# A change to a kernel

A Trainium2 kernel in raw Bass. Each change is traced through the code before it is run; then its result is given, and at the end why.

## The inputs

From the reference program:

~~~python
D_MODEL = 1024
BATCH = 1
SEQ = 1024
DEPTH = 1
CTX_LEN = 256
GRID_W = 64
N_MOD = 6
EPS = 1e-6
GLA_HEADS = 4
GLA_DK = 64
GLA_DV = 128
GLA_LR = 16
GLA_TAU = 16.0
GLA_CHUNK = 64
ML_HEADS = 4
ML_DH = 128
ML_CHUNK = 64
CONV_K = 3
N_GROUPS = 4
EXP_PER_GROUP = 8
N_EXPERTS = N_GROUPS * EXP_PER_GROUP
TOP_K = 2
D_EXPERT = 512
MOE_BLOCK = 128
GLA_QK_W = GLA_HEADS * GLA_DK
GLA_V_W = GLA_HEADS * GLA_DV
ML_W = ML_HEADS * ML_DH
MIX_W = GLA_V_W + ML_W
IN_SPLITS = (GLA_QK_W, GLA_QK_W, GLA_V_W, GLA_V_W, 2 * GLA_LR, 2 * ML_W, ML_W, ML_W, 2 * ML_HEADS, 2 * ML_HEADS)
IN_W = sum(IN_SPLITS)
D_MIX = 1024
HG_HEADS = 4
HG_KDIM = 128
HG_VDIM = 128
HG_WIDTH = HG_HEADS * HG_VDIM
HG_CHUNK = 64
SW_HEADS = 4
SW_HDIM = 64
SW_WIDTH = SW_HEADS * SW_HDIM
SW_PATTERNS = ((128, 1), (512, 4), (2048, 16))
SW_BLOCK = 128
RK_HEADS = 4
RK_HDIM = 64
RK_WIDTH = RK_HEADS * RK_HDIM
RK_DECAY_LORA = 64
RK_AAA_LORA = 64
RK_MV_LORA = 32
RK_GATE_LORA = 128
RK_GN_EPS = 64e-5
D_FF = 2816
def setup_inputs(seed=0):
    out = dict(first_inputs(seed))
    for name, value in second_inputs(seed + 1).items():
        if name != "x":
            out[name + "_2"] = value
    return out
def setup_inputs(seed=0):
    import zlib
    import numpy as np
    out = dict(_drawn_inputs(seed))
    spreads = {}
    factors = {'ml_conv_b': 8.0,
     'ml_i_b': 32.304,
     'ml_norm_g': 3.135,
     'router_group_b': 3.39,
     'router_expert_b': 4.132,
     'norm_mix_g_2': 3.732,
     'norm_ffn_g_2': 14.378,
     'norm_ple_g_2': 200.0,
     'final_norm_g_2': 22.097,
     'hgrn_gnorm_g_2': 25.276,
     'rwkv_w2_2': 8.0,
     'rwkv_a0_2': 4.74,
     'rwkv_a2_2': 4.954,
     'rwkv_k_k_2': 17.669,
     'rwkv_k_a_2': 3.34,
     'rwkv_ln_w_2': 200.0,
     'rwkv_ln_b_2': 200.0,
     'ffn_conv_b_2': 14.155,
     'ple_gate_2': 22.36,
     'p_2': 8.0,
     'ple_proj_2': 8.0}
    for name, (base, spread) in spreads.items():
        noise = np.random.default_rng([zlib.crc32(name.encode()), seed]).standard_normal(out[name].shape)
        drawn = base * np.exp(spread * noise) if base else spread * noise
        out[name] = jnp.asarray(drawn.astype(out[name].dtype))
    for name, factor in factors.items():
        out[name] = (out[name] * factor).astype(out[name].dtype)
    return out
~~~

## The kernel

This version passes the check below. Parts that the changes do not touch are left out, as marked.

~~~python
from contextlib import ExitStack, contextmanager
from dataclasses import dataclass
import math
import numpy as np
import concourse.bass as bass
from concourse import mybir
F32 = mybir.dt.float32
I32 = mybir.dt.int32
F32R = mybir.dt.float32r
ALU = mybir.AluOpType
ACT = mybir.ActivationFunctionType
AX = mybir.AxisListType
P = 128
D = 1024
KT = D // P
T = 1024
NCTX = 256
TALL = NCTX + T
TSCAN = TALL + NCTX
NCH = TALL // P
# ... lines 21 to 24 left out
NE, EPG, NG, DE = 32, 8, 4, 512
BR = 64
NBLK = 2 * T // BR + NE
# ... lines 28 to 57 left out
    mult = one((dist >= 0) & (dist <= 128)) + one((dist >= 0) & (dist % 4 == 0) & (dist <= 512)) \
# ... lines 59 to 61 left out
    last = levels + ("ident", "mean1024", "eps")
# ... lines 63 to 72 left out
    def __init__(self, eng, sem, base=0, n=0):
        self.eng, self.sem, self.base, self.n = eng, sem, base, n
# ... lines 75 to 81 left out
class Core:
    def __init__(self, nc, A, const_at, const, wide, out, stack):
        self.nc, self.A, self.out, self.stack = nc, A, out, stack
# ... lines 85 to 87 left out
    def sb(self, name, shape, dt=F32, stack=None, fill=True, packed=0):
        on = stack or self.stack
        tensor = on.enter_context(self.nc.sbuf_tensor(name, shape, dt))
        odd = -(math.prod(shape[1:]) + packed) % 64
        if odd and fill:
            on.enter_context(self.nc.sbuf_tensor(name + "_fill", [shape[0], odd], dt))
        return tensor
    def ps(self, name, shape, stack, dt=F32):
        return stack.enter_context(self.nc.psum_tensor(name + "_psum", shape, dt))
# ... lines 97 to 103 left out
    def sem(self, name):
        self.held.append(self.nc.alloc_semaphore(name))
        return self.held[-1]
    def dram(self, name, shape, dt=F32):
        self.scratch[name] = self.nc.dram_tensor(name, shape, dt, kind="Internal").ap()
# ... lines 109 to 126 left out
    def __init__(self, K, st, g, NR, homes=None):
        self.K, self.g, self.NR, self.NW = K, g, NR, 512
# ... lines 129 to 137 left out
        self.s_bias, self.s_mm, self.s_ev, self.s_t, self.s_col = (K.sem(f"{name}_{x}") for x in ("bias", "mm", "biased", "turned", "cols"))
# ... lines 139 to 179 left out
    K.const = K.sb("const", [P, K.const_dram.shape[1]], fill=False)
    K.vec_tiles = -(-sum(n for _, n in VECS) // P)
    K.cols = K.sb("cols", [P, K.vec_tiles * P])
    K.modcols = K.sb("modcols", [P, 64])
    K.col_at, at = {}, 0
    for name, n in VECS:
        K.col_at[name] = at
        at += n
def stage_enter(K):
    nc, A = K.nc, K.A
    total = sum(n for _, n in VECS)
    ntile, last = K.vec_tiles, total % P
# ... lines 192 to 196 left out
    with K.stage() as st:
        rows = [K.sb(f"vec_rows{i}", [P, P], stack=st) for i in range(ntile)]
# ... lines 199 to 204 left out
        pt = [K.ps(f"turn_ps{i}", [P, 2, BANK], st) for i in range(NB)]
        s_front, s_rest, s_rows, s_cond, s_tc, s_zero, s_sil, s_vec = (K.sem(f"enter_{x}") for x in ("const", "const_rest", "rows", "cond", "cond_turned", "zero", "silu", "vec_turned"))
        s_x = [K.sem(f"enter_x{i}") for i in range(NX)]
        s_t, s_c, s_sq, s_used, s_ln, s_rt, s_g = (K.sem(f"enter_{x}") for x in ("turned", "copied", "squares", "squares_used", "log", "rstd", "gain"))
# ... lines 209 to 332 left out
def half_norm(K, st, name, src, dst, gain, h, pm, ring=None, rstd=None):
# ... lines 334 to 338 left out
    s_sq, s_used, s_rt, s_n, s_hi, s_lo = (K.sem(f"{name}_{x}") for x in ("sq", "sq_used", "rstd", "normed", "hi", "lo"))
    to = lambda k: sq[k % NB][:] if parts else dst[:, k, :]
# ... lines 341 to 365 left out
def stage_norm(K, name, src, dst, ntok, gain, shift=None, scale=None, requests=None):
    W = min(512, ntok)
    parts = isinstance(dst, tuple)
    with K.stage() as st:
# ... lines 370 to 375 left out
        s_sq, s_used, s_rt, s_n, s_g, s_out, s_hi, s_lo = (
# ... lines 377 to 379 left out
        to = lambda h, k: tmp[k % NB][:] if parts else at(dst, h, k)
# ... lines 381 to 454 left out
def stage_gemm_f(K, name, groups, src, ntok, whole=None, residual=None, gcol=None, ctx=None, beside=None, first=None, following=None):
    npair = sum(g[1] for g in groups) // (2 * P)
    NT = ntok // BANK
    with K.stage() as st:
        U = range(2)
# ... lines 460 to 468 left out
        with K.nc.Block() as block:
            @block.sync
            def _(sp):
# ... lines 472 to 479 left out
                if following is not None:
                    raw, _, _, w = following
# ... lines 482 to 484 left out
            def _(dve):
                flat = residual[:].rearrange("p k t -> p (k t)") if residual is not None else None
                def weights(u, n):
# ... lines 488 to 514 left out
                if following is not None:
                    raw, high, low, w = following
# ... lines 517 to 541 left out
            if residual is None:
                @block.scalar
                def _(act):
                    base, stored = 0, 0
                    for w, ncol, dst, func, scale, with_ctx in groups:
                        n, ndma = (T + NCTX, 2) if with_ctx else (ntok, 1)
                        with act.Fori(0, ncol // (2 * P)) as i:
                            for u in U:
# ... lines 550 to 554 left out
                                rows = bass.ds(i * 2 * P + u * P, P)
# ... lines 556 to 564 left out
def stage_gemm_t(K, name, groups, toks, bufs=2, ready=None, outs=None):
    NB = 4
    with K.stage() as st:
# ... lines 568 to 575 left out
        stored = [0] * NB
# ... lines 577 to 628 left out
def stage_project(K, tiles):
# ... lines 630 to 632 left out
    NT, NH = len(tiles), T // BANK
# ... lines 634 to 636 left out
    with K.stage() as st:
        U = range(2)
        sb = lambda n, shape: K.sb(f"in1_{n}", shape, stack=st, fill=False)
# ... lines 640 to 652 left out
        s_up, s_gst, s_gin, s_lg, s_lb, s_la, s_lf, s_lst, s_cc, s_sum = (K.sem(f"in1_{x}") for x in ("up", "gates_stored", "gates_in", "logits", "biased", "log1p", "logdecay", "decay_stored", "columns_copied", "decay_sums"))
        s_ga, s_gv, s_gv0, s_end, s_chain, s_mp, s_mcol, s_ex, s_col, s_rows = (
# ... lines 655 to 660 left out
        end = [P - 1, 0]
# ... lines 662 to 666 left out
        with nc.Block() as block:
# ... lines 668 to 703 left out
            def _(sp):
                def weights(t):
# ... lines 706 to 785 left out
            def _(dve):
                def weights(t):
# ... lines 788 to 889 left out
            def _(act):
# ... lines 891 to 925 left out
                stored = [0, 0]
# ... lines 927 to 948 left out
def stage_values(K, name, groups, gkT, toks):
# ... lines 950 to 952 left out
    R, W, NB, NR, NC, NK = 16, 64, 4, 3, D // P, 4
# ... lines 954 to 957 left out
    with K.stage() as st:
        U = range(2)
        sb = lambda n, shape: K.sb(f"{name}_{n}", shape, stack=st)
# ... lines 961 to 964 left out
        rows = sb("key_rows", [P, NCH, P])
        pm = [K.ps(f"{name}_ps{i}", [P, BANK], st) for i in range(NB)]
        pt = K.ps(f"{name}_turn", [P, 12, P], st)
        s_w, s_o = [K.sem(f"{name}_w{i}") for i in range(NR)], [K.sem(f"{name}_o{i}") for i in range(NB)]
        s_in, s_cs = ([K.sem(f"{name}_{n}{u}") for u in U] for n in ("conv_in", "conv_stored"))
        s_z, s_wh, s_wl, s_mm, s_ev, s_tap, s_ctx, s_act, s_t, s_tc, s_ts, s_gk = (K.sem(f"{name}_{n}") for n in (
            "zero", "wh", "wl", "mm", "ev", "taps", "ctx_taps", "silu", "turned", "rows", "rows_stored", "gkeys"))
        stored = [0] * NB
        with nc.Block() as block:
# ... lines 974 to 979 left out
            def _(sp):
                def weights(g, ks):
# ... lines 982 to 988 left out
                def image(j):
# ... lines 990 to 995 left out
                    raw = mk[j * P:(j + 1) * P, NCTX:TALL] if j < NK else mq[c, :]
# ... lines 997 to 1043 left out
            def _(act):
                def weights(g):
# ... lines 1046 to 1096 left out
            def _(dve):
                def weights(g):
# ... lines 1099 to 1132 left out
def stage_gla(K):
# ... lines 1134 to 1148 left out
    with K.stage() as st:
# ... lines 1150 to 1167 left out
        arrived = lambda k: sum(loads(m) for m in range(k % NB, k + 1, NB))
# ... lines 1169 to 1350 left out
def stage_mlstm(K):
    nc = K.nc
    qk, vT, kT, rows = K.scratch["mqkF"], K.scratch["vT"], K.scratch["mkT"], K.scratch["ml_rows"]
# ... lines 1354 to 1364 left out
    with K.stage() as st:
# ... lines 1366 to 1384 left out
        arrived = lambda k: sum(loads(m) for m in range(k % NB, k + 1, NB))
# ... lines 1386 to 1389 left out
        with nc.Block() as block:
# ... lines 1391 to 1504 left out
            def _(dve):
# ... lines 1506 to 1517 left out
                for k, (j, d) in enumerate(units):
# ... lines 1519 to 1530 left out
                    end = P - 1 if d == 0 else 0
# ... lines 1532 to 1542 left out
def stage_out(K, name, w, x, tiles, gcol=None, part=None):
    NR, NF, NV, NG, AHEAD = 3, 3, 4, 3, 2
# ... lines 1545 to 1550 left out
    with K.stage() as st:
        U = range(2)
# ... lines 1553 to 1558 left out
        slot = lambda n: n if n < 3 else (n - 3) % 2
        before = lambda n: [m for m in range(n) if slot(m) == slot(n)]
# ... lines 1561 to 1568 left out
        s_wh, s_wl, s_c, s_cd, s_sq, s_mean, s_ln, s_rs, s_st, s_val, s_hi, s_lo = (K.sem(f"{name}_{n}") for n in (
# ... lines 1570 to 1576 left out
        with K.nc.Block() as block:
            @block.sync
            def _(sp):
                def weights(n):
                    if before(n):
                        sp.wait_ge(s_wl, before(n)[-1] + 1)
                    sp.dma_start(wt[slot(n)], w[:, n * P:(n + 1) * P].rearrange("(k p) n -> p k n", p=P)).then_inc(s_w[slot(n)], 16)
# ... lines 1584 to 1614 left out
            def _(act):
                def arrived(i):
                    if i in loaded:
                        n = loaded.index(i)
                        act.wait_ge(s_v[n % NV], 16 * (n // NV + 1))
# ... lines 1620 to 1639 left out
                def high(i):
# ... lines 1641 to 1644 left out
                    act.activation(x[0][:, tiles[i].k, :].bitcast(F32R), final(i), ACT.Copy).then_inc(s_hi, 1)
# ... lines 1646 to 1654 left out
            def _(pe):
# ... lines 1656 to 1674 left out
                def product(n, i, first, last):
                    k = tiles[i].k
                    for h in U:
                        t = slice(h * BANK, (h + 1) * BANK)
                        mm = matmul3(pe, pm[n % NF][:, h, :], (wh[n % NF][:, k, :], wl[n % NF][:, k, :]), (x[0][:, k, t], x[1][:, k, t]),
                                     start=first, stop=last)
                    if last:
# ... lines 1682 to 1704 left out
            def _(dve):
                def weights(n):
                    dve.wait_ge(s_w[slot(n)], 16 * (len(before(n)) + 1))
                    if n >= NF:
                        dve.wait_ge(s_o[n % NF], n // NF)
                    split(dve, wt[slot(n)], wh[n % NF][:], wl[n % NF][:], s_wh, n + 1).then_inc(s_wl, 1)
# ... lines 1711 to 1717 left out
                def finished(i):
# ... lines 1719 to 1721 left out
                    r, step = rank[i], Count(dve, s_st, 0, steps(i))
# ... lines 1723 to 1740 left out
                for n in range(NF):
                    weights(n)
# ... lines 1743 to 1749 left out
                for n in range(N):
                    if n + NF < N:
                        weights(n + NF)
# ... lines 1753 to 1766 left out
def mixer_one(K):
# ... lines 1768 to 1770 left out
    K.mixstack = K.stack.enter_context(ExitStack())
    K.csil = K.sb("cond_silu", [P, 8, 2], stack=K.mixstack, fill=False)
    K.mlcol = K.sb("ml_cols", [P, 3, 2, NCH, 4], stack=K.mixstack, fill=False)
    K.ecol = K.sb("gla_decay_cols", [P, 2 * NCH, 2, 2], stack=K.mixstack, fill=False)
    K.gains = K.sb("n1_gains", [P, 2, KT], stack=K.mixstack, packed=16 + 24 * NCH + 8 * NCH)
    with ExitStack() as norm:
        pair = lambda n, t: tuple(K.sb(f"{n}_{x}", [P, KT, t], stack=norm) for x in ("hi", "lo"))
        K.x, K.ctx = pair("hN", T), pair("ctxN", NCTX)
        rows = norm.enter_context(ExitStack())
        K.ctxF = K.sb("ctxF", [P, KT, NCTX], stack=rows)
# ... lines 1781 to 1787 left out
        stage_project(K, cols(GQ, 256, gq, ACT.Copy, 0.125, False) + cols(GK, 256, gk, ACT.Copy, 1.0, True)
                      + cols(MQK + 512, 512, mk, ACT.Copy, 1.0, True) + cols(MQK, 512, mq, ACT.Copy, 1.0, False)
                      + cols(GG, 512, ggF, ACT.Silu, 1.0, False) + cols(MO, 512, moF, ACT.Sigmoid, 1.0, False))
        rows.close()
# ... lines 1792 to 1794 left out
    K.mixF = K.sb("mixF", [P, KT, T], stack=K.mixstack)
# ... lines 1796 to 1803 left out
def stage_route(K):
    nc, A = K.nc, K.A
    xrows = K.dram("moe_x", [T, D])
    NT, NU = T // P, 2 * T // P
    NL = NG + NE
    NS, FAR = NBLK + 2, 65536.0
    with K.stage() as st:
# ... lines 1811 to 1817 stand in the diff
        oh, pre = sb("onehot", [P, NU, NE]), sb("prefix", [P, NU, NE])
        cnt, cnti = sb("count", [P, NE]), sb("count_i", [P, NE], I32)
        nb, bend, base = sb("blocks", [P, NE]), sb("blk_end", [P, NE]), sb("base", [P, NE])
        dest, desti, parti = sb("dest", [P, NU]), sb("dest_i", [P, NU], I32), sb("dest_part", [P, 2, NU], I32)
        part = sb("part", [P, 2, NU])
        low, high = sb("low", [P, NU, P]), sb("high", [P, NU, NS])
        past, owner = sb("past", [P, NS, NE]), sb("owner", [P, NS])
        far, wrap, yf, side = sb("far", [P, NS]), sb("wrap", [P, NS]), sb("slot", [P, NS]), sb("side", [P, 1])
        pt = [K.ps(f"route_turn{i}", [P, 2, BANK], st) for i in range(2)]
        pl2 = [K.ps(f"route_logits{h}", [P, BANK], st) for h in range(2)]
        pm = K.ps("route_mix", [P, BANK], st)
# ... lines 1829 to 1837 stand in the diff
        tok = lambda h: slice(64 * h, 64 * h + NL)
        with nc.Block() as block:
            @block.sync
# ... lines 1841 to 1848 stand in the diff
                    for k in range(KT):
                        mm = pe.transpose(pt[i % 2][:, k // 4, (k % 4) * P:(k % 4 + 1) * P], K.hN[:, k, i * P:(i + 1) * P], K.c("ident"))
                    mm.then_inc(s_t, 1)
                for k in range(KT):
                    for h in range(2):
                        mm = pe.matmul(pl2[h][tok(h), :], rw[:, k, :], K.hN[:, k, h * BANK:(h + 1) * BANK], start=k == 0, stop=k == KT - 1)
                mm.then_inc(s_lt, 1)
                turn(0)
                pe.wait_ge(s_lc, 2)
# ... lines 1858 to 1860 left out
                mm.then_inc(s_lg, 1)
                for i in range(1, NT):
                    if i >= 2:
                        pe.wait_ge(s_tc, i - 1)
                    turn(i)
                pe.wait_ge(s_oh, 2)
                pe.matmul(pr[:].rearrange("p u e -> p (u e)"), K.c("before"), oh[:].rearrange("p u e -> p (u e)"), start=True, stop=False)
                pe.matmul(pr[:].rearrange("p u e -> p (u e)"), K.c("ones"), pre[:].rearrange("p u e -> p (u e)"),
                          start=False, stop=True).then_inc(s_rank, 1)
                pe.matmul(pc, K.c("ones"), pre[:, NU - 1, :], start=True, stop=False)
                pe.matmul(pc, K.c("ones"), oh[:, NU - 1, :], start=False, stop=True).then_inc(s_tot, 1)
                for u in range(NU):
                    if u in (0, NU // 2):
                        pe.wait_ge(s_hot, 2 if u == 0 else 4)
                    mm = pe.matmul(pv, low[:, u, :], high[:, u, :], start=u == 0, stop=u == NU - 1)
                mm.then_inc(s_slot, 1)
            @block.scalar
            def _(act):
                act.preload_act_table_set("exp_and_others")
                act.wait_ge(s_lt, 1)
# ... lines 1881 to 1887 stand in the diff
                act.wait_ge(s_ex, 2)
                act.activation(v[:, 1, :], v[:, 1, :], ACT.Exp).then_inc(s_ex, 1)
            @block.vector
            def _(dve):
                step = Count(dve, s_step)
# ... lines 1893 to 1899 left out
                dve.wait_ge(s_lt, 1)
                dve.tensor_copy(lgt[:, 0, :], pl2[0][tok(0), :]).then_inc(s_lc, 1)
                dve.wait_ge(s_lg, 1)
# ... lines 1903 to 1914 left out
                for k in range(2):
                    o = oh[:, k * NT:(k + 1) * NT, :]
                    step(dve.tensor_reduce(v[:, k, :], em[:], AX.X, ALU.max))
                    step(dve.tensor_tensor(o, em[:], bc(v[:, k, :], NE), ALU.is_equal))
                    first_of(o, NE, o)
# ... lines 1920 to 1925 left out
                dve.sem_inc(s_oh, 2)
                dve.wait_ge(s_ex, 1)
# ... lines 1928 to 1930 left out
                dve.sem_inc(s_ex, 1)
                dve.wait_ge(s_tot, 1)
# ... lines 1933 to 1937 left out
                step(dve.tensor_tensor_scan(bend[:], K.c("ones")[:, 0:NE], nb[:], 0.0, ALU.mult, ALU.add))
                step(dve.tensor_tensor(base[:], bend[:], nb[:], ALU.subtract))
                step(dve.tensor_scalar(base[:], base[:], float(BR), None, ALU.mult))
                dve.wait_ge(s_rank, 1)
                step(dve.tensor_tensor(pre[:], pr[:], base[:].unsqueeze(1).to_broadcast([P, NU, NE]), ALU.add))
# ... lines 1943 to 1945 left out
                step(dve.tensor_scalar(parti[:, 0, :], desti[:], BR - 1, None, ALU.bitwise_and))
# ... lines 1947 to 1951 left out
                for h in range(2):
                    u = slice(h * NU // 2, (h + 1) * NU // 2)
                    for a in range(2):
                        dve.tensor_tensor(low[:, u, a * BR:(a + 1) * BR], iota[:, 0:BR].unsqueeze(1).to_broadcast([P, NU // 2, BR]),
                                          bc(lo[:, u], BR), ALU.is_equal).then_inc(s_hot, 1)
                dve.wait_ge(s_ex, 3)
                step(dve.tensor_scalar(v[:, 0, :], v[:, 1, :], 1.0, None, ALU.add))
                step(dve.reciprocal(v[:, 0, :], v[:, 0, :]))
                step(dve.tensor_tensor(K.moe_w[:, 0, :], v[:, 0, :], gsum[:], ALU.mult))
                step(dve.tensor_tensor(K.moe_w[:, 1, :], K.moe_w[:, 0, :], v[:, 1, :], ALU.mult))
                step(dve.tensor_tensor(past[:], iota[:, 0:NS].unsqueeze(2).to_broadcast([P, NS, NE]),
                                       bend[:].unsqueeze(1).to_broadcast([P, NS, NE]), ALU.is_ge))
# ... lines 1964 to 1969 stand in the diff
                step(dve.tensor_scalar(far[:], pv, 0.5, FAR, ALU.is_lt, ALU.mult))
                step(dve.scalar_tensor_tensor(yf[:], pv, -1.0, far[:], ALU.add, ALU.add))
                step(dve.tensor_scalar(wrap[:], pv, float(T) + 0.5, -float(T), ALU.is_gt, ALU.mult))
                step(dve.tensor_reduce(side[:], K.c("ident")[:, BR:P], AX.X, ALU.add))
                step(dve.tensor_scalar(far[:], yf[:], 2.0, side[:], ALU.mult, ALU.add))
                step(dve.tensor_copy(K.moe_yi[:], far[:]))
                step(dve.tensor_tensor(yf[:], yf[:], wrap[:], ALU.add))
# ... lines 1977 to 1983 stand in the diff
    eng.dma_start(dst, w).then_inc(sem, 16)
def stage_experts(K):
    nc = K.nc
    HALF = D // 2
    xrows = K.scratch["moe_x"].rearrange("t (a d) -> (t a) d", a=2)
    yb = K.dram("moe_y", [2 * T, D]).rearrange("t (a d) -> (t a) d", a=2)
    KE, FH = DE // P, DE // 2
    UP, DOWN = range(KT), range(KT, NCHUNK)
# ... lines 1992 to 2007 stand in the diff
                                        "y", "y_free", "stored"))
# ... lines 2009 to 2038 stand in the diff
                        following(i * 2 + (u + 2), u, i * 16 + 32)
            @block.gpsimd
            def _(pool):
                def gather(at):
                    pool.indirect_dma_start(xr[:], None, xrows, bass.IndirectOffsetOnAxis(ap=at, axis=0),
                                            bounds_check=2 * T - 1, oob_is_err=False).then_inc(s_x, 16)
                def scatter(at):
                    pool.indirect_dma_start(yb, bass.IndirectOffsetOnAxis(ap=at, axis=0), y[:], None,
                                            bounds_check=4 * T - 1, oob_is_err=False).then_inc(s_st, 16)
# ... lines 2048 to 2050 left out
                n = count(pool)
# ... lines 2052 to 2056 left out
                scatter(K.moe_yi[:, NBLK + 1:NBLK + 2])
                pool.wait_ge(s_t, 1)
                gather(K.moe_xi[:, 1:2])
                gated(0)
                pool.wait_ge(s_t, 2)
                gather(K.moe_xi[:, 2:3])
                with pool.Fori(0, n - 1) as i:
                    gated(i + 1)
                    pool.wait_ge(s_st, i * 16 + 16)
                    pool.sem_inc(s_yfree, 1)
                    pool.wait_ge(s_t, i + 3)
                    pool.tensor_copy(cx[:], K.moe_xi[:, bass.ds(i + 3, 1)]).then_inc(s_at, 1)
                    pool.wait_ge(s_at, i * 2 + 2)
                    pool.sem_inc(s_go, 1)
                    gather(cx[:])
                    pool.tensor_copy(cy[:], K.moe_yi[:, bass.ds(i, 1)]).then_inc(s_at, 1)
                    pool.wait_ge(s_at, i * 2 + 3)
                    pool.wait_ge(s_ye, i + 2)
                    pool.sem_inc(s_go, 1)
                    scatter(cy[:])
                pool.wait_ge(s_st, n * 16)
                pool.sem_inc(s_yfree, 1)
                pool.tensor_copy(cy[:], K.moe_yi[:, bass.ds(n - 1, 1)]).then_inc(s_at, 1)
                pool.wait_ge(s_at, n * 2)
                pool.sem_inc(s_go, 1)
                pool.wait_ge(s_ye, n + 1)
                pool.sem_inc(s_go, 1)
                scatter(cy[:])
                pool.wait_ge(s_st, n * 16 + 16)
                pool.wait_ge(s_x, n * 16 + 32)
            @block.tensor
            def _(pe):
                def turn(b):
                    pe.wait_ge(s_x, b * 16 + 16)
                    for k in range(KT // 2):
                        mm = pe.transpose(pt[:, k, :], xr[:, k * P:(k + 1) * P], K.c("ident"))
                    mm.then_inc(s_t, 1)
                def up(b, e):
                    pe.wait_ge(s_xt, b + 1)
                    for c in UP:
                        pe.wait_ge(s_have[c], e + 1)
                        f = w[:, c, :].rearrange("p (a f) -> p a f", a=2)
                        for j in U:
                            mm = pe.matmul(pu[lanes(j), :, :], xt[:, c % (KT // 2), lanes(c // (KT // 2))], f[:, :, j * FH:(j + 1) * FH],
                                           start=c == 0, stop=c == KT - 1)
                        mm.then_inc(s_used[c], 1)
                def turn_h(b):
                    pe.wait_ge(s_h, b + 1)
# ... lines 2105 to 2116 stand in the diff
                        mm.then_inc(s_used[c], 1)
                n = count(pe)
                turn(0)
                up(0, 0)
# ... lines 2121 to 2132 stand in the diff
                    act.wait_ge(s_t, b + 1)
                    act.activation(xt[:], pt[:], ACT.Copy).then_inc(s_xt, 1)
                def silu(b):
                    act.wait_ge(s_used[KT - 1], b + 1)
                    act.activation(h[:], pu[:, 0, :], ACT.Silu).then_inc(s_up, 1)
                    act.activation(hu[:], pu[:, 1, :], ACT.Copy).then_inc(s_sg, 1)
                def h_copied(b):
                    act.wait_ge(s_ht, b + 1)
                    act.activation(ht[:], ph[:], ACT.Copy).then_inc(s_htc, 1)
                def copy_out(b):
# ... lines 2143 to 2160 stand in the diff
    yb = K.scratch["moe_y"]
    NT, NB, NQ = T // P, 3, 4
    QT = T // NQ
    with K.stage() as st:
        U = range(2)
        sb = lambda n, shape: K.sb(f"comb_{n}", shape, stack=st)
        a = [[sb(f"{k}_{u}", [P, D]) for u in range(NB)] for k in range(2)]
# ... lines 2168 to 2170 left out
        pt = [K.ps(f"comb_ps{u}", [P, 2, 4, P], st) for u in U]
        means_of = [K.ps(f"comb_means{q}", [P, 2, QT], st) for q in range(NQ)]
        s_g = [[K.sem(f"comb_in{k}{u}") for u in range(NB)] for k in range(2)]
        s_m, s_w, s_t, s_h, s_gn, s_sq, s_st, s_ln, s_rt, s_x, s_hi, s_lo = (K.sem(f"comb_{n}") for n in (
# ... lines 2175 to 2177 left out
        with nc.Block() as block:
            @block.sync
            def _(sp):
                for i in range(NT):
                    if i >= NB:
                        sp.wait_ge(s_t, i - NB + 1)
# ... lines 2184 to 2189 left out
            def _(act):
                def weighted(i):
                    act.wait_ge(s_g[1][i % NB], 16 * (i // NB + 1))
                    act.activation(a[1][i % NB][:], a[1][i % NB][:], ACT.Copy, scale=K.moe_w[:, 1, i:i + 1]).then_inc(s_m, 1)
                def squares(q):
                    act.wait_ge(s_h, 2 * q + 2)
                    if q >= 2:
                        act.wait_ge(s_st, q - 1)
                    act.activation(sq[q % 2][:], cols(K.hF, q), ACT.Square).then_inc(s_sq, 1)
                def roots(q):
                    act.wait_ge(s_st, q + 1)
# ... lines 2201 to 2205 left out
                def high(q):
                    act.wait_ge(s_x, 8 * q + 8)
                    act.activation(cols(x[0], q).bitcast(F32R), tmp[q % 2][:], ACT.Copy).then_inc(s_hi, 1)
# ... lines 2209 to 2225 left out
            def _(dve):
# ... lines 2227 to 2231 left out
                def added(i):
                    dve.wait_ge(s_t, i + 1)
                    for k in range(KT):
                        h = K.hF[:, k, i * P:(i + 1) * P]
                        ins = dve.scalar_tensor_tensor(h, pt[i % 2][:, k // 4, k % 4, :], gcol[:, k:k + 1], h, ALU.mult, ALU.add)
# ... lines 2237 to 2270 left out
            def _(pe):
                def turn(i):
# ... lines 2273 to 2276 left out
                    for k in range(KT):
                        mm = pe.transpose(pt[u][:, k // 4, k % 4, :], a[0][i % NB][:, k * P:(k + 1) * P], K.c("ident"))
                    mm.then_inc(s_t, 1)
                def means(q):
# ... lines 2281 to 2288 left out
                    mm.then_inc(s_st, 1)
# ... lines 2290 to 2297 left out
def moe(K):
    mc = K.modcols
    g = lambda n: K.cols[:, K.col_at[n]:K.col_at[n] + 8]
    plan = K.mixer_norm = K.stack.enter_context(ExitStack())
# ... lines 2302 to 2309 stand in the diff
            def requests(sp, s_in):
                for n, w, b in ((slice(0, NG), "router_group_w", "router_group_b"), (slice(NG, NG + NE), "router_expert_w", "router_expert_b")):
                    sp.dma_start(K.route_w[:, :, n], K.A[w][0].rearrange("(k p) n -> p k n", p=P)).then_inc(s_in, 16)
                    sp.dma_start(K.route_b[:, n], K.A[b][0].partition_broadcast(P)).then_inc(s_in, 16)
                for c in range(NEARLY):
                    request_expert(K, sp, K.exp_raw[c], c % NCHUNK, c // NCHUNK, s_in)
                sp.wait_ge(s_in, 16 * (4 + NEARLY))
            stage_norm(K, "n2", K.hF, K.hN, T, g("norm2_g"), shift=mc[:, 24:32], scale=mc[:, 32:40], requests=requests)
            stage_route(K)
        stage_experts(K)
    x = tuple(K.sb(f"hN3_{n}", [P, KT, T], stack=K.mixer_norm) for n in ("hi", "lo"))
    K.root1 = K.sb("root1", [P, T], stack=K.mixer_norm)
    K.in2_raw = [K.sb(f"in2_w{u}", [P, KT, P], stack=K.mixer_norm) for u in range(2)]
    stage_combine(K, x, mc[:, 40:48], g("final_norm_g"), g("norm_mix_g_2"))
    return x
HQ, HF_, HI, HG, BQ, BK, BV, CIN = 0, 512, 1024, 1536, 2048, 2304, 2560, 2816
LEVELS = (1, 2, 4, 8, 16, 32, 64)
def stage_hgrn(K):
# ... lines 2328 to 2330 left out
    H, NC, NL = 4, T // P, len(LEVELS)
    NS = NL + 1
    NU = H * NC
    HALF = NC // 2
    with K.stage() as st:
        U = range(2)
        sb = lambda n, shape: K.sb(f"hg_{n}", shape, stack=st)
# ... lines 2338 to 2344 left out
        pt, psu = K.ps("hg_turn", [P, HALF, P], st), K.ps("hg_su", [P, P], st)
        s_x, s_qv, s_st = ([K.sem(f"hg_{n}{u}") for u in U] for n in ("x_in", "qv_in", "stored"))
# ... lines 2347 to 2353 left out
        with nc.Block() as block:
            @block.sync
            def _(sp):
                for h in range(H):
                    w, rows = h % 2, slice(h * P, (h + 1) * P)
                    if h >= 2:
                        sp.wait_ge(s_b, h - 1)
                    sp.dma_start(x[w][:], fF[rows, :]).then_inc(s_x[w], 16)
                    if h >= 2:
                        sp.wait_ge(s_o, NC * (h - 1))
                    sp.dma_start(q[w][:], qF[rows, :]).then_inc(s_qv[w], 16)
                    sp.dma_start(vt[w][:], vT[:, rows].rearrange("(c t) v -> t c v", t=P)).then_inc(s_qv[w], 16)
            @block.gpsimd
            def _(pool):
# ... lines 2368 to 2370 left out
                for h in range(H):
                    for n in U:
                        pool.wait_ge(s_oc, 2 * h + n + 1)
                        pool.dma_start(out[h * P:(h + 1) * P, n * BANK:(n + 1) * BANK], od[n][:]).then_inc(s_st[n], 16)
                for n in U:
                    pool.wait_ge(s_st[n], H * 16)
            @block.scalar
            def _(act):
# ... lines 2379 to 2390 left out
                def keys_turned(h, n):
# ... lines 2392 to 2394 left out
                    act.activation(keT[h % 2][:, n * HALF:(n + 1) * HALF, :], pt[:], ACT.Copy).then_inc(s_ktc, 1)
# ... lines 2396 to 2414 left out
                def copied(h, n):
                    act.wait_ge(s_o, NC * h + HALF * (n + 1))
                    if h:
                        act.wait_ge(s_st[n], 16 * h)
                    act.activation(od[n][:], po[n][:].rearrange("p c t -> p (c t)"), ACT.Copy).then_inc(s_oc, 1)
# ... lines 2420 to 2435 left out
            def _(dve):
# ... lines 2437 to 2447 left out
                def prelude(h, s):
# ... lines 2449 to 2467 left out
                    elif s == 2:
# ... lines 2469 to 2471 left out
                        last = chunks(b[:])[:, :, P - 1:P].to_broadcast([P, NC, P])
                        dve.tensor_tensor(chunks(ke[:]), last, chunks(nb[:]), ALU.add).then_inc(s_kd, 1)
# ... lines 2474 to 2562 left out
def stage_windows(K):
# ... lines 2564 to 2566 left out
    NT = T // P
# ... lines 2568 to 2570 left out
    with K.stage() as st:
        U = range(2)
# ... lines 2573 to 2580 left out
        pt = K.ps("win_t", [P, 2, BANK], st)
        po = [K.ps(f"win_out{u}", [P, BANK], st) for u in U]
        s_zero, s_qk, s_mask, s_v, s_s, s_m, s_x, s_pt, s_pc, s_o, s_r, s_n, s_ft, s_st = (K.sem(f"win_{n}") for n in (
# ... lines 2584 to 2586 left out
        with nc.Block() as block:
            @block.sync
            def _(sp):
# ... lines 2590 to 2596 left out
                for a in U:
                    sp.wait_ge(s_fc[a], 1)
                    sp.dma_start(out[a * P:(a + 1) * P, :], oF[a][:]).then_inc(s_st, 16)
# ... lines 2600 to 2688 left out
def stage_rwkv_prep(K):
    nc, A = K.nc, K.A
    cin = K.scratch["cin"]
    NC, MID = T // RK_CH, RK_CH // 2 - 1
    DECAY = -float(np.exp(-0.5))
    with K.stage() as st:
        sb = lambda n, shape: K.sb(f"rp_{n}", shape, stack=st)
        raw = [sb(f"raw_{n}", [P, T + 1]) for n in ("r", "k", "v", "ranks", "gate")]
# ... lines 2697 to 2704 left out
        s_z, s_w, s_zc, s_in, s_mix, s_low, s_z3, s_sig, s_gc, s_vec, s_kk, s_sq, s_n, s_max, s_rt, s_e, s_bp, s_used, s_out = (
# ... lines 2706 to 2831 left out
def stage_rwkv(K):
    nc = K.nc
    f, y = K.rk, K.rk_y
    HD, NT, NL = 64, T // P, 5
    LV = (2, 4, 8, 16, 32)
    with K.stage() as st:
        sb = lambda n, shape: K.sb(f"rks_{n}", shape, stack=st)
        U = range(3)
# ... lines 2840 to 2849 left out
        s_d, s_fab, s_a, s_ab, s_fk, s_kk, s_t, s_tc, s_xt, s_xi, s_w, s_m, s_xx, s_x, s_kv, s_ra, s_sx, s_sxc, s_mn, s_ms, s_up, s_S, s_z, s_yz, s_y = (
# ... lines 2851 to 3072 left out
def mixer_two(K, x):
    A = K.A
# ... lines 3075 to 3091 left out
    with ExitStack() as mixed:
        K.rk_bonus, K.rk_gate, K.rk_y = (K.sb(f"rk_{n}", [P, 2, T], stack=mixed) for n in ("bonus", "gate", "y"))
# ... lines 3094 to 3098 left out
        rows = lambda n, u: K.scratch[n][u * P:(u + 1) * P, :]
# ... lines 3100 to 3102 left out
def stage_ffn_half(K, x, actT, halo, h, gain, own=None):
    up, down = K.A["ffn_up_2"][0], K.A["ffn_down_2"][0]
    NJ = NFF // P
    tok = slice(h * BANK, (h + 1) * BANK)
    with K.stage() as st:
        U = G = range(2)
# ... lines 3109 to 3121 left out
        with ExitStack() as squares:
            ring = [K.sb(f"up{h}_sq{n}", [P, BANK], stack=squares) for n in range(4)]
# ... lines 3124 to 3130 left out
        with K.nc.Block() as block:
# ... lines 3132 to 3243 left out
            def _(dve):
                def weights(g, n):
# ... lines 3246 to 3304 left out
def stage_embed(K, x):
    nc, A = K.nc, K.A
    NP, NT, NR, NO, NH = 2, T // P, 3, 4, T // BANK
# ... lines 3308 to 3312 left out
    with K.stage() as st:
        U = range(2)
# ... lines 3315 to 3317 left out
        hN, ring = K.sb("out_normed", [P, KT, BANK], stack=st), [K.sb(f"out_sq{i}", [P, BANK], stack=st) for i in range(4)]
        rstd = [K.sb(f"out_rstd{u}", [P, BANK], stack=st) for u in U]
        pg, pp = ([K.ps(f"ple_{n}{u}", [P, BANK], st) for u in U] for n in ("g", "p"))
        pt, pn = [K.ps(f"out_turn{i}", [P, BANK], st) for i in range(NR)], K.ps("out_mean", [P, BANK], st)
# ... lines 3322 to 3324 left out
        s_p, s_t, s_hi, s_src = (K.sem(f"ple_{n}") for n in ("in", "turned", "src_hi", "src"))
# ... lines 3326 to 3331 left out
        with nc.Block() as block:
# ... lines 3333 to 3456 left out
            def _(dve):
                def weights(n):
# ... lines 3459 to 3507 left out
        K = Core(nc, A, const_at, const, wide, out, stack)
        K.hF = K.sb("hF", [P, KT, T])
# ... lines 3510 to 3513 left out
def kernel(**inputs):
# ... lines 3515 to 3519 left out
    for name, a in inputs.items():
        a = np.ascontiguousarray(a)
        if a.size:
            arrays[f"in_{name}"] = a
            A[name] = nc.dram_tensor(f"in_{name}", a.shape, mybir.dt.from_np(a.dtype), kind="ExternalInput").ap()
# ... lines 3525 to 3531 left out
~~~

## The check

Each version is built for the chip and then run in the instruction-level simulator with its race detector on. The run must end, and the outputs must be finite and agree with the reference within bounds. A version can fail by a data race, a semaphore race, a deadlock, NaN or inf, wrong values, a read of memory that it has not written, or a refusal by the build. The simulator fills memory that was never written with NaN and refuses most reads of bytes that still belong to an earlier tile.

## Change 1, to the kernel above

~~~diff
--- before.py
+++ after.py
@@ -1811,7 +1811,8 @@
         sb = lambda n, shape, dt=F32: K.sb(f"route_{n}", shape, dt, stack=st)
         rw, rb, lg = K.route_w, K.route_b, sb("logits", [P, NT, NL])
         lgt = sb("logits_t", [NL, 2, BANK])
-        trow = [sb(f"rows{i}", [P, D]) for i in range(NT)]
+        NR = 4
+        trow = [sb(f"rows{i}", [P, D]) for i in range(NR)]
         gmax, ge, gsum, idx = sb("gmax", [P, NT]), sb("gexp", [P, NT, NG]), sb("gsum", [P, NT]), sb("idx", [P, NT])
         oh4, em, cand = sb("group", [P, NT, NG]), sb("masked", [P, NT, NE]), sb("cand", [P, NT, NE])
         v = sb("top", [P, 2, NT])
@@ -1829,9 +1830,10 @@
         pl = pm[:, 0:NT * NL].rearrange("p (t n) -> p t n", n=NL)
         pc, pv = pm[:, NT * NL:NT * NL + NE], pm[:, NT * NL + NE:NT * NL + NE + NS]
         pr = K.ps("route_rank", [P, NU, NE], st)
-        s_lt, s_lc, s_lg, s_t, s_tc, s_step, s_ex, s_oh, s_rank, s_tot, s_hot, s_slot, s_st = (
+        s_st = [K.sem(f"route_stored{i}") for i in range(NR)]
+        s_lt, s_lc, s_lg, s_t, s_tc, s_step, s_ex, s_oh, s_rank, s_tot, s_hot, s_slot = (
             K.sem(f"route_{x}") for x in ("logits_t", "logits_copied", "logits", "turned", "copied", "step", "exp", "onehot", "rank",
-                                          "count", "hot", "slot", "stored"))
+                                          "count", "hot", "slot"))
         iota = K.c("iota")
         iota32 = iota[:, 0:NE]
         bc = lambda ap, n: ap.unsqueeze(2).to_broadcast([P, ap.shape[1], n])
@@ -1841,8 +1843,9 @@
             def _(sp):
                 for i in range(NT):
                     sp.wait_ge(s_tc, i + 1)
-                    sp.dma_start(xrows[i * P:(i + 1) * P, :], trow[i][:]).then_inc(s_st, 16)
-                sp.wait_ge(s_st, 16 * NT)
+                    sp.dma_start(xrows[i * P:(i + 1) * P, :], trow[i % NR][:]).then_inc(s_st[i % NR], 16)
+                for s in s_st:
+                    sp.wait_ge(s, 16 * NT // NR)
             @block.tensor
             def _(pe):
                 def turn(i):
@@ -1881,7 +1884,9 @@
                 act.activation(lgt[:, 1, :], pl2[1][tok(1), :], ACT.Copy).then_inc(s_lc, 1)
                 for i in range(NT):
                     act.wait_ge(s_t, i + 1)
-                    act.activation(trow[i][:], pt[i % 2][:].rearrange("p a b -> p (a b)"), ACT.Copy).then_inc(s_tc, 1)
+                    if i >= NR:
+                        act.wait_ge(s_st[i % NR], 16 * (i // NR))
+                    act.activation(trow[i % NR][:], pt[i % 2][:].rearrange("p a b -> p (a b)"), ACT.Copy).then_inc(s_tc, 1)
                     if i == 0:
                         act.wait_ge(s_step, 3)
                         act.activation(ge[:], ge[:], ACT.Exp).then_inc(s_ex, 1)
@@ -1964,6 +1969,8 @@
                 step(dve.tensor_reduce(owner[:], past[:], AX.X, ALU.add))
                 step(dve.tensor_scalar(owner[:], owner[:], float(NE - 1), None, ALU.min))
                 step(dve.tensor_copy(K.blk_of[:], owner[:]))
+                step(dve.tensor_scalar(K.blk_slot[:], K.blk_of[:], 1, None, ALU.bitwise_and))
+                step(dve.tensor_scalar(K.blk_slot[:], K.blk_slot[:], NCHUNK - KT, None, ALU.mult))
                 step(dve.memset(K.blk_at[:], 0))
                 step(dve.tensor_copy(K.blk_at[:, 1:NE + 1], bend[:]))
                 dve.wait_ge(s_slot, 1)
@@ -1977,7 +1984,7 @@
                 step(dve.tensor_scalar(far[:], yf[:], 2.0, side[:], ALU.mult, ALU.add))
                 step(dve.tensor_copy(K.moe_xi[:], far[:]))
 NCHUNK = KT + DE // P
-NEARLY = 13
+NEARLY = NCHUNK
 def request_expert(K, eng, dst, c, e, sem):
     w1, w2 = K.A["expert_w_in"][0].rearrange("e k n -> (e k) n"), K.A["expert_w_out"][0].rearrange("e k n -> (e k) n")
     w = w1[bass.ds(e * D + c * P, P), :] if c < KT else w2[bass.ds(e * DE + (c - KT) * P, P), :]
@@ -1992,16 +1999,16 @@
     with K.stage() as st:
         U = range(2)
         sb = lambda n, shape, dt=F32: K.sb(f"exp_{n}", shape, dt, stack=st)
+        up_raw = K.exp_up, sb("w_raw_up1", [P, KT, 2 * DE])
+        raw = [[up_raw[u][:, c, :] if c < KT else K.exp_down[:, u * KE + c - KT, :] for c in range(NCHUNK)] for u in U]
         w = sb("w", [P, NCHUNK, 2 * DE])
-        late = sb("w_raw_late", [P, 2 * NCHUNK - NEARLY, 2 * DE])
-        ring = [*K.exp_raw, *(late[:, c, :] for c in range(2 * NCHUNK - NEARLY))]
-        raw = [ring[0:NCHUNK], ring[NCHUNK:2 * NCHUNK]]
         xr, xt = sb("rows", [P, HALF]), sb("x", [P, KT // 2, P])
         h, hu, ht, y = sb("h", [P, FH]), sb("h_up", [P, FH]), sb("h_turned", [P, KE // 2, P]), sb("y", [P, HALF])
         cx, cy = (K.sb(f"exp_{n}", [P, 1], I32, stack=st, fill=False) for n in ("x_at", "y_at"))
         pt, pu, ph, py = (K.ps(f"exp_{n}", [P, *shape], st) for n, shape in (
             ("turn", [KT // 2, P]), ("up", [2, FH]), ("turn_h", [KE // 2, P]), ("down", [BANK])))
         s_raw = [[K.sem(f"exp_w_raw{u}_{c}") for c in range(NCHUNK)] for u in U]
+        s_down = [K.sem(f"exp_w_down{k}") for k in range(KE)]
         s_have, s_used = ([K.sem(f"exp_{n}{c}") for c in range(NCHUNK)] for n in ("w", "w_used"))
         s_at, s_go, s_x, s_t, s_xt, s_up, s_sg, s_h, s_ht, s_htc, s_ye, s_yfree, s_st = (
             K.sem(f"exp_{n}") for n in ("row_numbers", "row_numbers_in", "rows", "turned", "x", "up", "silu", "h", "h_turned", "h_copied",
@@ -2009,30 +2016,46 @@
         lanes = lambda j: slice(j * BR, (j + 1) * BR)
         count = lambda eng: eng.value_load(K.blk_at[0:1, NE:NE + 1], min_val=NE, max_val=NBLK)
         expert = lambda eng, b: eng.value_load(K.blk_of[0:1, bass.ds(b, 1)], min_val=0, max_val=NE - 1)
+        slot = lambda eng, b: eng.value_load(K.blk_slot[0:1, bass.ds(b, 1)], min_val=0, max_val=KE)
         with nc.Block() as block:
             @block.sync
             def _(sp):
+                def request(u, c, e):
+                    request_expert(K, sp, raw[u][c], c, e, s_raw[u][c])
+                def following(i, u):
+                    e = i * 2 + (u + 2)
+                    for c in UP:
+                        sp.wait_ge(s_have[c], i * 2 + (u + 1))
+                        request(u, c, e)
+                    end = sp.value_load(K.blk_at[0:1, bass.ds(i * 2 + (u + 1), 1)], min_val=1, max_val=NBLK)
+                    for c in DOWN:
+                        sp.wait_ge(s_down[c - KT], end)
+                        request(u, c, e)
                 for n in range(NEARLY):
                     sp.sem_inc(s_raw[n // NCHUNK][n % NCHUNK], 16)
                 for n in range(NEARLY, 2 * NCHUNK):
-                    request_expert(K, sp, ring[n], n % NCHUNK, n // NCHUNK, s_raw[n // NCHUNK][n % NCHUNK])
+                    request(n // NCHUNK, n % NCHUNK, n // NCHUNK)
                 with sp.Fori(0, NE // 2 - 1) as i:
                     for u in U:
-                        for c in range(NCHUNK):
-                            sp.wait_ge(s_have[c], i * 2 + (u + 1))
-                            request_expert(K, sp, raw[u][c], c, i * 2 + (u + 2), s_raw[u][c])
+                        following(i, u)
             @block.vector
             def _(dve):
                 def copied(u, c, n):
                     dve.wait_ge(s_raw[u][c], n)
                     dve.tensor_copy(w[:, c, :], raw[u][c]).then_inc(s_have[c], 1)
+                def arrived(u, n):
+                    for c in DOWN:
+                        dve.wait_ge(s_raw[u][c], n)
+                        dve.sem_inc(s_have[c], 1)
                 def following(e, u, n):
                     begin = dve.value_load(K.blk_at[0:1, bass.ds(e, 1)], min_val=1, max_val=NBLK)
-                    for c in range(NCHUNK):
+                    for c in UP:
                         dve.wait_ge(s_used[c], begin)
                         copied(u, c, n)
-                for c in range(NCHUNK):
+                    arrived(u, n)
+                for c in UP:
                     copied(0, c, 16)
+                arrived(0, 16)
                 following(1, 1, 16)
                 with dve.Fori(0, NE // 2 - 1) as i:
                     for u in U:
@@ -2105,12 +2128,12 @@
                     for k in range(KE // 2):
                         mm = pe.transpose(ph[:, k, :], h[:, k * P:(k + 1) * P], K.c("ident"))
                     mm.then_inc(s_ht, 1)
-                def down(b, e):
+                def down(b):
                     pe.wait_ge(s_htc, b + 1)
                     pe.wait_ge(s_ye, b + 1)
                     for c in DOWN:
                         k = c - KT
-                        pe.wait_ge(s_have[c], e + 1)
+                        pe.wait_ge(s_down[k], b + 1)
                         for j in U:
                             mm = pe.matmul(py[lanes(j), :], ht[:, k % (KE // 2), lanes(k // (KE // 2))], w[:, c, j * HALF:(j + 1) * HALF],
                                            start=k == 0, stop=k == KE - 1)
@@ -2121,12 +2144,11 @@
                 turn(1)
                 turn_h(0)
                 with pe.Fori(0, n - 1) as i:
-                    last, this = expert(pe, i), expert(pe, i + 1)
-                    up(i + 1, this)
+                    up(i + 1, expert(pe, i + 1))
                     turn(i + 2)
-                    down(i, last)
+                    down(i)
                     turn_h(i + 1)
-                down(n - 1, NE - 1)
+                down(n - 1)
             @block.scalar
             def _(act):
                 def turned(b):
@@ -2143,18 +2165,28 @@
                     act.wait_ge(s_used[NCHUNK - 1], b + 1)
                     act.wait_ge(s_yfree, b + 1)
                     act.activation(y[:], py[:], ACT.Copy).then_inc(s_ye, 1)
+                def down_weights(b, e, r):
+                    for k in range(KE):
+                        act.wait_ge(s_have[KT + k], e + 1)
+                        act.wait_ge(s_used[KT + k], b)
+                        act.activation(w[:, KT + k, :], K.exp_down[:, bass.ds(r + k, 1), :].rearrange("p o n -> p (o n)"), ACT.Copy).then_inc(s_down[k], 1)
                 act.preload_act_table_set("silu_and_others")
                 n = count(act)
                 act.sem_inc(s_ye, 1)
                 turned(0)
+                for k in range(KE):
+                    act.wait_ge(s_have[KT + k], 1)
+                    act.activation(w[:, KT + k, :], K.exp_down[:, k, :], ACT.Copy).then_inc(s_down[k], 1)
                 silu(0)
                 turned(1)
                 h_copied(0)
                 with act.Fori(0, n - 1) as i:
+                    e, r = expert(act, i + 1), slot(act, i + 1)
                     silu(i + 1)
                     turned(i + 2)
                     copy_out(i)
                     h_copied(i + 1)
+                    down_weights(i + 1, e, r)
                 copy_out(n - 1)
 def stage_combine(K, x, gcol, g1, g2):
     nc = K.nc
@@ -2302,8 +2334,11 @@
     K.moe_w = K.sb("moe_w", [P, 2, T // P], stack=plan)
     K.moe_xi, K.moe_yi = (K.sb(f"moe_{x}_rows", [P, NBLK + 2], I32, stack=plan) for x in "xy")
     K.blk_at, K.blk_of = K.sb("blk_at", [P, NE + 1], I32, stack=plan), K.sb("blk_of", [P, NBLK + 2], I32, stack=plan)
+    K.blk_slot = K.sb("blk_slot", [P, NBLK + 2], I32, stack=plan)
     with ExitStack() as weights:
-        K.exp_raw = [K.sb(f"exp_w_raw{c}", [P, 2 * DE], stack=weights)[:] for c in range(NEARLY)]
+        K.exp_down = K.sb("exp_w_raw_down", [P, 2 * (NCHUNK - KT), 2 * DE], stack=weights)
+        K.exp_up = K.sb("exp_w_raw_up", [P, KT, 2 * DE], stack=weights)
+        K.exp_raw = [K.exp_up[:, c, :] for c in range(KT)] + [K.exp_down[:, c, :] for c in range(NCHUNK - KT)]
         with ExitStack() as norm:
             K.hN = K.sb("hN2", [P, KT, T], stack=norm)
             K.route_w, K.route_b = K.sb("route_w", [P, KT, NG + NE], stack=norm), K.sb("route_b", [P, NG + NE], stack=norm)
~~~

### Trace

1. The diff, hunk by hunk.
 - Route: `trow` becomes a ring of `NR = 4` tiles with `s_st` a list of four semaphores. The sync stores, the sync end waits and the ScalarE copies are re-indexed.
 - Route VectorE: two steps fill the new int32 `K.blk_slot`.
 - `NEARLY` goes from 13 to 12.
 - Experts tiles: `up_raw` and `s_down[0..3]` are new and `raw` is rebuilt; `late` and `ring` go.
 - Sync: `following` waits `s_have` for UP and `s_down` for DOWN.
 - VectorE copies only UP chunks; `arrived` passes DOWN arrivals on.
 - PE `down` waits `s_down[k]`.
 - ScalarE copies DOWN weights into `w[:, 8..11]` for each block.
 - `moe`: allocates `blk_slot`, `exp_down` and `exp_up`, and builds `exp_raw` from views.

2. Route ring. For i=0..3 ScalarE fills slots 0..3 without a store wait, and nothing has used them. For i=4, `act.wait_ge(s_st[i % NR], 16 * (i // NR))` asks for 16 on slot 0, which is the full increment of store 0. For i=7 it asks for 16 on slot 3. Each semaphore has one DMA in flight, because store i+4 is issued only after `s_tc >= i+5`, which follows that wait. The end wait is 16*8//4 = 32 on each, which is two stores. Can this wait hang? Store i needs only `s_tc >= i+1`, already given, so no cycle forms.

3. `blk_slot`. `step(dve.tensor_scalar(K.blk_slot[:], K.blk_of[:], 1, None, ALU.bitwise_and))` reads int32 `blk_of`, written one step earlier; the form matches the `desti[:], BR - 1` line. The multiply by NCHUNK-KT = 4 turns 0/1 into 0/4, exact in the fp32 ALU. Does the same-engine read see fresh data? All three go through `step = Count(dve, s_step)`, whose body is left out, but it is the counter that orders every dependent chain here, such as `base` after `base`. The immediate is a Python int on an arithmetic op; the printed lines show no refusal, and this stays a small residue. Shapes are both [128, 66], since NBLK = 32+32 = 64.

4. Early loads. `exp_raw` has 8 + 4 = 12 entries and the request loop covers c=0..11, expert 0. The wait is 16*(4+12). In the experts stage `sp.sem_inc` raises `s_raw[0][0..11]` to 16. Requests n=12..23 go to `raw[1][0..11]`, expert 1: `up_raw[1]` rows 0..7 and `exp_down` rows 4..7. Every raw chunk is written once before its reader, and `raw[0]` DOWN is `exp_down` rows 0..3, the same bytes as `exp_raw[8..11]`.

5. Space. One chunk is 1024*4 = 4 KiB. The weights scope grows from 52 to 64 KiB. Route loses 16 KiB of `trow`, so it falls by about 4 KiB. Experts had 13 + 11 = 24 raw chunks and now has 16 + 8 = 24, so only `blk_slot` with its fill, 512 bytes, is added. The norm stage gains 12 KiB, but it holds `hN`, the weights and its own W=512 tiles, whose list is left out; route's stage adds about 16 KiB of `trow` plus more than 30 KiB of tables over the same base. A full total cannot be formed because the const width is left out. Growth where pressure is highest is small.

6. ScalarE writes of `w` DOWN. Block 0: waits `s_have[8+k] >= 1`, copies `exp_down` row k, raises `s_down[k]` to 1. At i=0, `down_weights(1, e, r)` waits `s_used[8+k] >= 1`, which is `down(0)` finished with that chunk, then raises `s_down` to 2. PE `down(1)` waits `s_down[k] >= 2`. A middle block b=20 waits `s_used >= 20` and gives 21. The last, n-1, gives n, and `down(n - 1)` waits n. Can PE read chunk k of block b while ScalarE writes b+1? The `s_used >= b+1` wait closes it; the increment rides on the last matmul, and the Trainium skill's TensorE page states that matmuls complete in program order.

7. The right expert's weights. Expert e=2i+u+2 is loaded into `raw[u]`, so parity picks the slot; r = 4*(e&1) gives rows 0..3 or 4..7. `bass.ds(r + k, 1)` tops out at 4+3 = 7 of 8. `slot` is bounded by KE = 4. `e + 1` on `s_have` means that expert's arrival has been passed on. Block 0 is taken as expert 0; `min_val=NE` on the count and `min_val=1` on `blk_at` presume a block for each expert, as `following(1, 1, 16)` already does.

8. Is raw DOWN overwritten while ScalarE still needs it? Sync, replacing expert x = 2i+u, loads `end` from `blk_at[x+1]`, which is `bend[x]`. The last block of x is bend[x]-1 and its copy raises `s_down[k]` to bend[x]. For counts 1,2,...: x=0 waits 1, x=1 waits 3. The last trip i=14, u=1 waits bend[29] before loading expert 31. The increment is on the activation itself, so the read is complete.

9. `arrived`: VectorE waits `s_raw[u][c] >= n`, then `sem_inc`. A sequencer increment does not by itself signal a preceding engine operation, but here it only has to pass on a DMA wait, and the data landed at the full count. Values: n=16 for experts 0 and 1, then i*16+32, so 32 for experts 2 and 3. Two DMAs on one `s_raw` cannot overlap: the new request needs `s_down`, hence ScalarE's `s_have` wait, hence VectorE's earlier wait. Only VectorE increments `s_have[8..11]`.

10. Deadlock question: sync blocks on `s_down >= bend[x]` before requesting UP of x+3. Reaching that count needs ScalarE to pass blocks of x: PE `up` of those blocks, and `down` of earlier ones. None needs expert x+1. `down_weights(bend[x]-1)` comes after `h_copied` of the same block, which needs `turn_h`, issued by PE after `down(bend[x]-2)`. That needs `s_down` from the previous trip. VectorE waiting in `arrived` for x+2 has already delivered x+1. PE `up(i+1)` at a boundary needs x+1 UP, already queued. The chain closes without a cycle.

11. `s_ye` and table use: `copy_out(i)` still comes before `h_copied(i+1)`, so `down(i+1)` finds `s_ye >= i+2`. `Copy` appears in every activation set, by the Trainium skill's ScalarE page. The operand is fp32 SBUF to fp32 SBUF with a one-row step in dim 0, legal for ScalarE.

12. Weighing. The riskiest new access is the DMA over `exp_down` beside ScalarE's register-offset read; `sp.wait_ge(s_down[c - KT], end)` closes it. Remaining doubts are the int immediate in the multiply and the unseen space headroom. The forecast is a pass.

Verdict before the run: it passes the check (chance of passing: 87 in 100).

### Result

The version passed the check. It also gave the right result on a Trainium2 chip.

## Why change 1 passed

A near version read memory that it had not written, or went out of bounds:

~~~text
RuntimeError: Attempt to read data for sbuf tensor exp_w_raw (id: 306) accessed memory that's potentially conflicting with
  - exp_w_raw0 (line 90, 
~~~

From that version to this one (the hunks that bear on the fault; 6 others are left out):

~~~diff
--- before.py
+++ after.py
@@ -1995,5 +2000,6 @@
         U = range(2)
         sb = lambda n, shape, dt=F32: K.sb(f"exp_{n}", shape, dt, stack=st)
-        ring = sb("w_raw", [P, 2 * NCHUNK, 2 * DE])
+        up_raw = K.exp_up, sb("w_raw_up1", [P, KT, 2 * DE])
+        raw = [[up_raw[u][:, c, :] if c < KT else K.exp_down[:, u * KE + c - KT, :] for c in range(NCHUNK)] for u in U]
         w = sb("w", [P, NCHUNK, 2 * DE])
         xr, xt = sb("rows", [P, HALF]), sb("x", [P, KT // 2, P])
@@ -2011,10 +2017,10 @@
         count = lambda eng: eng.value_load(K.blk_at[0:1, NE:NE + 1], min_val=NE, max_val=NBLK)
         expert = lambda eng, b: eng.value_load(K.blk_of[0:1, bass.ds(b, 1)], min_val=0, max_val=NE - 1)
-        slot = lambda eng, b: eng.value_load(K.blk_slot[0:1, bass.ds(b, 1)], min_val=0, max_val=NCHUNK)
+        slot = lambda eng, b: eng.value_load(K.blk_slot[0:1, bass.ds(b, 1)], min_val=0, max_val=KE)
         with nc.Block() as block:
             @block.sync
             def _(sp):
                 def request(u, c, e):
-                    request_expert(K, sp, ring[:, u * NCHUNK + c, :], c, e, s_raw[u][c])
+                    request_expert(K, sp, raw[u][c], c, e, s_raw[u][c])
                 def following(i, u):
                     e = i * 2 + (u + 2)
@@ -2037,5 +2043,5 @@
                 def copied(u, c, n):
                     dve.wait_ge(s_raw[u][c], n)
-                    dve.tensor_copy(w[:, c, :], ring[:, u * NCHUNK + c, :]).then_inc(s_have[c], 1)
+                    dve.tensor_copy(w[:, c, :], raw[u][c]).then_inc(s_have[c], 1)
                 def arrived(u, n):
                     for c in DOWN:
@@ -2164,5 +2170,5 @@
                         act.wait_ge(s_have[KT + k], e + 1)
                         act.wait_ge(s_used[KT + k], b)
-                        act.activation(w[:, KT + k, :], ring[:, bass.ds(r + (KT + k), 1), :].rearrange("p o n -> p (o n)"), ACT.Copy).then_inc(s_down[k], 1)
+                        act.activation(w[:, KT + k, :], K.exp_down[:, bass.ds(r + k, 1), :].rearrange("p o n -> p (o n)"), ACT.Copy).then_inc(s_down[k], 1)
                 act.preload_act_table_set("silu_and_others")
                 n = count(act)
@@ -2171,5 +2177,5 @@
                 for k in range(KE):
                     act.wait_ge(s_have[KT + k], 1)
-                    act.activation(w[:, KT + k, :], ring[:, KT + k, :], ACT.Copy).then_inc(s_down[k], 1)
+                    act.activation(w[:, KT + k, :], K.exp_down[:, k, :], ACT.Copy).then_inc(s_down[k], 1)
                 silu(0)
                 turned(1)
@@ -2331,5 +2337,7 @@
     K.blk_slot = K.sb("blk_slot", [P, NBLK + 2], I32, stack=plan)
     with ExitStack() as weights:
-        K.exp_raw = [K.sb(f"exp_w_raw{c}", [P, 2 * DE], stack=weights)[:] for c in range(NEARLY)]
+        K.exp_down = K.sb("exp_w_raw_down", [P, 2 * (NCHUNK - KT), 2 * DE], stack=weights)
+        K.exp_up = K.sb("exp_w_raw_up", [P, KT, 2 * DE], stack=weights)
+        K.exp_raw = [K.exp_up[:, c, :] for c in range(KT)] + [K.exp_down[:, c, :] for c in range(NCHUNK - KT)]
         with ExitStack() as norm:
             K.hN = K.sb("hN2", [P, KT, T], stack=norm)
@@ -2344,5 +2352,5 @@
             stage_norm(K, "n2", K.hF, K.hN, T, g("norm2_g"), shift=mc[:, 24:32], scale=mc[:, 32:40], requests=requests)
             stage_route(K)
-    stage_experts(K)
+        stage_experts(K)
     x = tuple(K.sb(f"hN3_{n}", [P, KT, T], stack=K.mixer_norm) for n in ("hi", "lo"))
     K.root1 = K.sb("root1", [P, T], stack=K.mixer_norm)
~~~

The easiest place to break is the hand-over of the early loads. Twelve chunks of expert 0 are requested during `stage_norm`, and `stage_experts` reads them later. They must still be live then, under the tensor that the DMA wrote. Here `K.exp_raw` is only a list of views of `K.exp_up` and `K.exp_down`, and `raw[0]` is made of the same two tensors. `stage_experts(K)` is called inside `with ExitStack() as weights:`, so neither tensor is released first. The ScalarE read with a register offset stays within `K.exp_down`: r is 0 or 4, and row 4 + 3 = 7 of 8.

The near version wrote `NEARLY` separate tiles `exp_w_raw{c}` (its value of `NEARLY` is not printed). It called `stage_experts(K)` after their scope had closed, and read the early chunks through a new tensor, `ring = sb("w_raw", ...)`, named `exp_w_raw`. The message names that pair: a read of `exp_w_raw` against `exp_w_raw0`. The rule comes from the message and the stated check: the simulator refuses most reads, through another tile, of bytes that still belong to an earlier tile. Which read fired is not printed; likely the first VectorE copy of chunk 0. Wrong data on a chip was not shown for the near version (not run).

The trace in hindsight. The forecast was right. Step 4 came nearest to the deciding point: it matched `raw[0]` to the "same bytes as `exp_raw[8..11]`". It did not say that the tensors are also the same and still open, and step 12 put the main risk in overwriting `exp_down`, which steps 8 and 9 do close. The 24 raw chunks, 64 KiB scope, 512 bytes for `blk_slot`, last row 7 and last wait on bend[29] all hold.

Step 3 rested on the body of `Count`, which is left out, and on an untested integer immediate; step 5 rested on a total that cannot be formed. The pass settles the immediate and the space; the chip gave the right result too.

To carry over. When data loaded early is read by a later stage, check that the reader uses the same tensor that the DMA wrote and that the tensor's scope is still open, not merely that a new tensor may land on the same bytes.
